# A change to a kernel

A Trainium2 kernel in Tile for eight cores. Each change is traced through the code before it is run; then its result is given, and at the end why.

## The inputs

From the reference program:

~~~python
D_MODEL = 1024
BATCH = 1
SEQ = 256
DEPTH = 2
N_MIXERS = 2
N_MOBA_LAYERS = (DEPTH + 1) // 2
N_DIFF_LAYERS = DEPTH // 2
MOBA_HEAD_DIM = 64
MOBA_HEADS = D_MODEL // MOBA_HEAD_DIM
MOBA_BLOCK = 256
MOBA_TOPK = 3
MOBA_Q_CHUNK = 16
DIFF_HEAD_DIM = 64
DIFF_HEADS = D_MODEL // (2 * DIFF_HEAD_DIM)
DIFF_Q_BLOCK = 128
D_FF = 4 * D_MODEL
ROPE_THETA = 500000.0
MOBA_ROT = MOBA_HEAD_DIM // 4
DIFF_ROT = DIFF_HEAD_DIM // 4
DEEPNORM_ALPHA = (2.0 * DEPTH) ** 0.25
DEEPNORM_BETA = (8.0 * DEPTH) ** -0.25
LN_EPS = 1e-5
SUBLN_EPS = 1e-5
ADA_SCALE = 0.1
NEG_INF = -1e30
kernel_name = "moba_diffattn_deepnorm_adaln_hybrid"
_drawn_inputs = setup_float32
def setup_float32(seed: int = 0) -> dict:
    key = jax.random.key(0)
    ks = jax.random.split(key, 20)
    D = D_MODEL
    nrm = lambda k, shape: jax.random.normal(k, shape, dtype=jnp.float32)
    in_col_scale = jnp.concatenate([jnp.ones((2 * D,), jnp.float32),
                                    jnp.full((D,), DEEPNORM_BETA, jnp.float32)])
    return {
        "x": nrm(ks[0], (BATCH, SEQ, D)),
        "c": nrm(ks[1], (BATCH, D)),
        "moba_w_in": nrm(ks[2], (N_MOBA_LAYERS, D, 3 * D)) * D ** -0.5 * in_col_scale,
        "moba_w_out": nrm(ks[3], (N_MOBA_LAYERS, D, D)) * D ** -0.5 * DEEPNORM_BETA,
        "diff_w_in": nrm(ks[4], (N_DIFF_LAYERS, D, 3 * D)) * D ** -0.5 * in_col_scale,
        "diff_w_out": nrm(ks[5], (N_DIFF_LAYERS, D, D)) * D ** -0.5 * DEEPNORM_BETA,
        "diff_lam_q1": nrm(ks[6], (N_DIFF_LAYERS, DIFF_HEAD_DIM)) * 0.1,
        "diff_lam_k1": nrm(ks[7], (N_DIFF_LAYERS, DIFF_HEAD_DIM)) * 0.1,
        "diff_lam_q2": nrm(ks[8], (N_DIFF_LAYERS, DIFF_HEAD_DIM)) * 0.1,
        "diff_lam_k2": nrm(ks[9], (N_DIFF_LAYERS, DIFF_HEAD_DIM)) * 0.1,
        "diff_subln_g": 1.0 + 0.02 * nrm(ks[10], (N_DIFF_LAYERS, 2 * DIFF_HEAD_DIM)),
        "ada_w": nrm(ks[11], (DEPTH, D, 6 * D)) * D ** -0.5 * ADA_SCALE,
        "ada_b": 0.02 * nrm(ks[12], (DEPTH, 6 * D)),
        "ln_g": 1.0 + 0.02 * nrm(ks[13], (DEPTH, 2, D)),
        "ln_b": 0.02 * nrm(ks[14], (DEPTH, 2, D)),
        "mlp_w_up": nrm(ks[15], (DEPTH, D, D_FF)) * D ** -0.5,
        "mlp_w_down": nrm(ks[16], (DEPTH, D_FF, D)) * D_FF ** -0.5 * DEEPNORM_BETA,
    }
def setup_float32(seed=0):
    import zlib
    import numpy as np
    out = dict(_drawn_inputs(seed))
    spreads = {}
    factors = {'diff_lam_q1': 200.0, 'diff_lam_k1': 3.524, 'diff_lam_k2': 200.0, 'diff_subln_g': 22.343}
    for name, (base, spread) in spreads.items():
        noise = np.random.default_rng([zlib.crc32(name.encode()), seed]).standard_normal(out[name].shape)
        drawn = base * np.exp(spread * noise) if base else spread * noise
        out[name] = __import__('jax').numpy.asarray(drawn.astype(out[name].dtype))
    for name, factor in factors.items():
        out[name] = (out[name] * factor).astype(out[name].dtype)
    return out
def setup_inputs():
    return {k: jnp.asarray(v).astype(jnp.bfloat16) for k, v in setup_float32(0).items()}
~~~

## The kernel

This version passes the check below. Parts that the changes do not touch are left out, as marked.

~~~python
import math
import numpy as np
import ml_dtypes
import concourse.bass as bass
from concourse import mybir
BF = mybir.dt.bfloat16
F32 = mybir.dt.float32
AF = mybir.ActivationFunctionType
OP = mybir.AluOpType
AX = mybir.AxisListType
D, SEQ, NC = 1024, 256, 8
ALPHA = 4.0 ** 0.25
EPS = 1e-5
LAM_INIT = 0.8 - 0.6 * math.exp(-0.3)
ALL8 = ("core_a", "core_b", "hbm")
def input_shard_spec():
    return {
        "c": (None, ALL8),
        "ada_w": (None, ALL8, None),
        "moba_w_out": (None, ALL8, None),
        "diff_w_out": (None, ALL8, None),
        "mlp_w_up": (None, None, ALL8),
# ... lines 23 to 27 left out
    ident = np.eye(128, dtype=np.float32)
# ... lines 29 to 34 left out
    tri = np.where(np.arange(128)[None, :] <= p[:, None], 0.0, -1e30).astype(np.float32)
    zero = np.zeros((128, 128), np.float32)
    mask = np.concatenate([zero, tri], 1)
# ... lines 38 to 48 left out
    small = np.concatenate([ident, rot, mask], 1).astype(ml_dtypes.bfloat16)
    return small, tab.astype(ml_dtypes.bfloat16)
def kernel(tc, ins, outs):
# ... lines 52 to 57 left out
    SYNC = mybir.DependencyInfo(mybir.DependencyClass.Sync, mybir.DependencyReason.DATA)
    V, S, PE, G = nc.vector, nc.scalar, nc.tensor, nc.gpsimd
    import contextlib
    ctx = contextlib.ExitStack()
    with ctx:
# ... lines 63 to 66 left out
        def sb(shape, dt, name, tag=None):
            return wp.tile(shape, dt, name=name, tag=tag or name)
        def ps(shape=(128, 512), dt=F32):
            return pp.tile(list(shape), dt, name="ps", tag="ps")
        warm_in = sb([128, 512], BF, "warm_in")
        V.memset(warm_in[:], 1.0)
        warm_out = pw.tile([128, 512], F32, name="warm")
        def warm(n):
            for _ in range(n):
                PE.matmul(warm_out[:], lhsT=warm_in[:, 0:128], rhs=warm_in[:], start=True, stop=True)
        ccol = sb([128, 1], BF, "ccol")
        S.dma_start(out=ccol[:], in_=ins["c"][0, :].rearrange("(p x) -> p x", x=1))
        small = sb([128, 512], BF, "small")
        S.dma_start(out=small[:, 0:256], in_=small_d[:, 0:256])
        S.preload_act_table_set("natural_log_exp_and_others")
        ada_w = ins["ada_w"]
        ADA = [(0, 0, 16), (0, 16, 8), (0, 24, 24), (1, 0, 24), (1, 24, 24)]
        ADN = [n for _, _, n in ADA]
        ada = [sb([128, n * 128], BF, f"ada{i}") for i, n in enumerate(ADN)]
        def load_ada(i, pieces=1):
            l, o, n = ADA[i]
            w = n * 128 // pieces
            return [nc.sync.dma_start(out=ada[i][:, j * w:(j + 1) * w], in_=ada_w[l, :, o * 128 + j * w:o * 128 + (j + 1) * w])
                    for j in range(pieces)]
# ... lines 91 to 93 left out
        wqkv = [sb([128, 8, 384], BF, f"wqkv{l}") for l in range(2)]
        def load_wqkv(l, js, ks=None):
            w = ins["moba_w_in" if l == 0 else "diff_w_in"]
            r = []
            for j in js:
                for k in ks or (0,):
                    kk = slice(k, k + 4) if ks else slice(0, 8)
                    src = w[0, :, bass.ds(pid * 128 + j * 1024, 128)].rearrange("(k p) n -> p k n", p=128)[:, kk, :]
                    r.append(nc.sync.dma_start(out=wqkv[l][:, kk, j * 128:(j + 1) * 128], in_=src))
            return r
        wout = [sb([128, 1024], BF, f"wout{l}") for l in range(2)]
        wup = [sb([128, 8, 512], BF, f"wup{l}") for l in range(2)]
        wdn = [sb([128, 4, 1024], BF, f"wdn{l}") for l in range(2)]
        def load_wout(l):
            w = ins["moba_w_out" if l == 0 else "diff_w_out"]
            return [nc.sync.dma_start(out=wout[l][:], in_=w[0, :, :])]
        def load_wup(l, ks):
            src = ins["mlp_w_up"][l, :, :].rearrange("(k p) n -> p k n", p=128)
            return [nc.sync.dma_start(out=wup[l][:, k:k + 4, :], in_=src[:, k:k + 4, :]) for k in ks]
        def load_wdn(l, ks=(0, 2), n=2):
            src = ins["mlp_w_down"][l, :, :].rearrange("(k p) n -> p k n", p=128)
            return [nc.sync.dma_start(out=wdn[l][:, k:k + n, :], in_=src[:, k:k + n, :]) for k in ks]
        xrow = sb([128, 2, 1024], BF, "xrow")
        for i in range(2):
            nc.sync.dma_start(out=xrow[:, i, :], in_=ins["x"][0, i * 128:(i + 1) * 128, :])
        load_wqkv(0, (0,), (0,))
        brow = sb([96, 128], BF, "brow")
        G.dma_start(out=brow[:], in_=ins["ada_b"].rearrange("l (t p) -> (l t) p", p=128))
        lrow = sb([65, 128], BF, "lrow")
        b8 = sb([8, 128], BF, "b8")
        lamr = sb([1, 4, 64], BF, "lamr")
        def load_rows():
            d = nc.sync.dma_start
            r = [d(out=lrow[0:32, :], in_=ins["ln_g"].rearrange("l i (t p) -> (l i t) p", p=128)),
                 d(out=lrow[32:64, :], in_=ins["ln_b"].rearrange("l i (t p) -> (l i t) p", p=128)),
                 d(out=b8[:], in_=ins["ln_b"][1, 1, :].rearrange("(t p) -> t p", p=128)),
                 d(out=lrow[64:65, :], in_=ins["diff_subln_g"][:, :])]
            for j, nm in enumerate(["diff_lam_q1", "diff_lam_k1", "diff_lam_q2", "diff_lam_k2"]):
                r.append(d(out=lamr[:, j, :], in_=ins[nm][:, :]))
            return r
        tab = sb([128, 512], BF, "tab")
        ident = small[:, 0:128]
        rot = small[:, 128:256]
        mask = (small[:, 384:512], small[:, 256:512])
        modE = [sb([128, 8, n], F32, f"modE{i}") for i, n in enumerate(ADN)]
        modM = [sb([128, n], F32, f"modM{i}") for i, n in enumerate(ADN)]
# ... lines 140 to 149 left out
        sel = sb([8, 128], BF, "sel")
# ... lines 151 to 154 left out
        with tc.collective(replica_groups=group, shared_outs=[t[:] for t in shared], sems=len(shared)) as cc:
            semof = dict(zip([id(t) for t in shared], cc.sems))
            def exchange(dst, src, **pat):
                s = semof[id(dst)]
                inc = cc.remote_dma_broadcast_einops(dst[:], src, remote_sem=s, **pat)
                trig = cc.last_trigger
                cc.wait_inc(s, inc, acquire=[dst[:]])
                return trig
            def gather(dst, src):
                return exchange(dst, src, repeat="R p f -> S p R f")
            def after(insts, trig):
                for i in insts:
                    tc.add_manual_dep(i.ins, trig.ins.name, SYNC, reason="load behind exchange")
            cT = sb([128, 1], BF, "cT")
            def gemv_mm(i, acc):
                for t in range(ADN[i]):
                    m = PE.matmul(acc[:, t:t + 1], lhsT=ada[i][:, t * 128:(t + 1) * 128], rhs=cT[:], start=True, stop=True)
                return m
            def gemv_send(i, acc, copy=V.tensor_copy):
                last = copy(modM[i][:], acc[:, 0:ADN[i]])
                gather(modE[i], modM[i][:])
                return last
            vecT = sb([128, 161], F32, "vecT")
            vec1 = sb([128, 96], F32, "vec1")
            md = [sb([128, n], F32, f"md{i}") for i, n in enumerate(ADN)]
            def mod_sum(i):
                V.tensor_reduce(md[i][:], modE[i][:].rearrange("p r n -> p n r"), AX.X, OP.add)
                o = ADA[i][0] * 48 + ADA[i][1]
                V.tensor_tensor(md[i][:], md[i][:], vec1[:, o:o + ADN[i]], OP.add)
            gateT = [md[1][:, 0:8]] + [md[i][:, 16:24] for i in (2, 3, 4)]
            lnT = vecT[:, 96:160].rearrange("p (b l i t) -> p b l i t", b=2, l=2, i=2)
            lnA = sb([128, 64], F32, "lnA")
            fold = [None, None, None, (lnT[:, 0, 1, 1, :], lnT[:, 1, 1, 1, :])]
            def fold_vec(i, e=V):
                l, n = i // 2, i % 2
                m = md[i + 2]
                a, b = sb([128, 8], F32, f"fa{i}"), sb([128, 8], F32, f"fb{i}")
                e.tensor_tensor(a[:], m[:, 8:16], lnT[:, 0, l, n, :], OP.mult)
                e.tensor_tensor(b[:], m[:, 8:16], lnT[:, 1, l, n, :], OP.mult)
                bb = sb([128, 8], BF, f"fbb{i}")
                e.tensor_tensor(bb[:], b[:], m[:, 0:8], OP.add)
                fold[i] = (a[:], bb[:])
            def bias_up(i):
                l = i // 2
                pb = ps()
                for m in range(4):
                    for k in range(8):
                        PE.matmul(pb[:, m:m + 1], lhsT=wup[l][:, k, m * 128:(m + 1) * 128], rhs=fold[i][1][:, k:k + 1],
                                  start=(m == 0 and k == 0), stop=(m == 3 and k == 7))
                bup[l] = sb([128, 4], F32, f"bup{l}")
                S.copy(bup[l][:], pb[:, 0:4])
            def bias_qkv():
                pb, pr = ps(), ps()
                for j in range(2):
# ... lines 209 to 219 left out
            def close_sum(i, t):
                pz = ps()
                for k in range(8):
                    PE.matmul(pz[:, 0:128], lhsT=ident, rhs=yE[i][t][:, k, :], start=(k == 0), stop=(k == 7))
                return pz
            resid = [None, None]
            def bc(x):
                return x.rearrange("p (c x) -> p c x", x=1).broadcast_to([128, 8, 16])
            def bp(x):
                return x.rearrange("p (x q) -> p x q", x=1).broadcast_to([128, 8, 16])
            def cp(x):
                return x.rearrange("p (c q) -> p c q", c=8)
            class Own:
                pass
            def close_z(i, t, pz):
                q = Own()
                q.f = lambda name, n=128, dt=F32: sb([128, n], dt, f"{name}{i}{t}", f"{name}{t}")
                q.zz = sb([128, 8, 2, 16], BF, f"zz{i}{t}", f"zz{t}")
                q.z = q.zz[:, :, 0, :]
                V.tensor_tensor(q.z, cp(pz[:, 0:128]), cp(resid[t]), OP.add)
                V.tensor_tensor(q.zz[:, :, 1, :], q.z, q.z, OP.mult)
                q.zA = q.f("zA")
                G.tensor_tensor(cp(q.zA[:]), q.z, bc(fold[i][0]), OP.mult)
                return q
            def close_stats(i, t, q):
                q.p = ps()
                for c in range(8):
                    PE.matmul(q.p[:, 0:32], lhsT=onesd[:], rhs=q.zz[:, c].rearrange("p a b -> p (a b)"), start=(c == 0), stop=(c == 7))
            def close_n(i, t, q, e):
                m, nv, w = q.f("m", 16), q.f("nv", 16), q.f("w")
                q.m, q.nv = m, nv
                V.tensor_copy(m[:], q.p[:, 0:16])
                V.tensor_tensor(nv[:], q.p[:, 0:16], m[:], OP.mult)
                V.tensor_tensor(nv[:], nv[:], q.p[:, 16:32], OP.subtract)
                S.activation(nv[:], nv[:], AF.Ln, bias=epsT[:], scale=-1.0)
                S.activation(nv[:], nv[:], AF.Exp, scale=-0.5)
                e.tensor_tensor(cp(w[:]), bc(fold[i][0]), bp(m[:]), OP.mult)
                e.tensor_tensor(q.zA[:], q.zA[:], w[:], OP.subtract)
            def close_h(i, t, q):
                hS = q.f("hS", 128, BF)
                last = V.tensor_tensor(cp(hS[:]), cp(q.zA[:]), bp(q.nv[:]), OP.mult)
                if i == 3:
                    PE.matmul(q.po[:, 0:128], lhsT=hS[:], rhs=ident, start=False, stop=True)
                    oS = q.f("oS", 128, BF)
                    last = S.copy(oS[:], q.po[:, 0:128])
                    exchange(fE[t], oS[:], repeat="R (o p) f -> S (R p) (o f)", sizes={"o": 8, "p": 16})
                elif i == 1:
                    exchange(hE[i][t], hS[:], repeat="R f (o p) -> S f (o R p)", sizes={"o": 8, "p": 16})
                else:
                    exchange(hE[i][t], hS[:], repeat="R f x -> S f (R x)")
                return last
            def residual(i, t, q, e=G):
                xn = q.f("xn")
                e.tensor_tensor(cp(xn[:]), q.z, bp(q.m[:]), OP.subtract)
                e.tensor_tensor(cp(xn[:]), cp(xn[:]), bp(q.nv[:]), OP.mult)
                e.tensor_tensor(cp(xn[:]), cp(xn[:]), bc(lnA[:, i * 8:i * 8 + 8]), OP.mult)
                e.tensor_tensor(cp(xn[:]), cp(xn[:]), bc(lnA[:, 32 + i * 8:40 + i * 8]), OP.add)
                resid[t] = xn[:]
            def y_send(i, t, y):
                exchange(yE[i][t], y[:].rearrange("p s c q -> p s (c q)"), rearrange="R p S f -> S p R f")
            def h_of(i, t):
                if i == 1:
                    return lambda k: hE[i][t][:, k * 128:(k + 1) * 128]
                v = hE[i][t][:].rearrange("p (r c q) -> p r c q", r=8, c=8)
                return lambda k: v[:, :, k, :]
            def y_evac(i, y, c, n, p, act):
                if act:
                    for x in range(n):
# ... lines 288 to 294 left out
            def y_tile(i, t):
                return sb([128, 8, 8, 16], BF, f"y{i}{t}", f"y{t}")
            TB = [[tab[:, t * 256 + j * 128:t * 256 + (j + 1) * 128].rearrange("p (o b) -> p o b", o=1).broadcast_to([128, 2, 128])
# ... lines 298 to 300 left out
            def qk_main(l, h, at, j):
                if j == 0:
                    at.p = ps()
                ks = order if l == 0 else range(8)
                for k in ks:
                    PE.matmul(at.p[:, j * 128:(j + 1) * 128], lhsT=wqkv[l][:, k, j * 128:(j + 1) * 128], rhs=h(k),
                              start=(j == 0 and k == ks[0]), stop=(j == 1 and k == ks[7]))
            def v_main(l, h, at):
                at.pv = ps()[:, 0:128]
                for k in range(8):
                    PE.matmul(at.pv, lhsT=h(k), rhs=wqkv[l][:, k, 256:384], start=(k == 0), stop=(l == 0 and k == 7))
                if l:
                    PE.matmul(at.pv, lhsT=oneb[:], rhs=bv[:], start=False, stop=True)
            def qk_copy(l, t, at):
                at.qk = sb([128, 256], BF, f"qk{l}{t}", f"qk{t}")
                if l == 0:
                    S.activation(at.qk[:, 0:128], at.p[:, 0:128], AF.Copy, scale=0.125)
                    S.copy(at.qk[:, 128:256], at.p[:, 128:256])
                else:
                    S.activation(at.qk[:, 0:128], at.p[:, 0:128], AF.Identity, bias=bqk[:, 0:1], scale=0.125)
                    S.activation(at.qk[:, 128:256], at.p[:, 128:256], AF.Identity, bias=bqk[:, 1:2])
            def v_copy(l, t, at):
                at.v = sb([128, 128], BF, f"v{l}{t}")
                S.copy(at.v[:], at.pv)
            def rope_mm(at):
                at.pr = ps()
                PE.matmul(at.pr[:, 0:256], lhsT=rot, rhs=at.qk[:], start=True, stop=True)
            def rope_dve(l, t, at):
                t1 = sb([128, 256], BF, f"rt1{l}{t}", f"rt1{t}")
                t2 = sb([128, 256], BF, f"rt2{l}{t}", f"rt2{t}")
                at.r = sb([128, 256], BF, f"qkr{l}{t}", f"qkr{t}")
                two = lambda x: x.rearrange("p (a b) -> p a b", a=2)
                V.tensor_tensor(two(t1[:]), two(at.qk[:]), TB[t][0], OP.mult)
                V.tensor_tensor(two(t2[:]), two(at.pr[:, 0:256]), TB[t][1], OP.mult)
                V.tensor_tensor(at.r[:], t1[:], t2[:], OP.add)
            def mask_mm(t, at):
                at.s = [ps(), ps()]
                for h in range(2):
                    PE.matmul(at.s[h][:, 0:128 * (t + 1)], lhsT=ident, rhs=mask[t], start=True, stop=False)
            def scores(t, at, ats):
                n = t + 1
                for h in range(2):
                    hp = slice(h * 64, h * 64 + 64)
                    for j in range(n):
                        PE.matmul(at.s[h][:, j * 128:(j + 1) * 128], lhsT=at.r[hp, 0:128], rhs=ats[j].r[hp, 128:256],
                                  start=False, stop=(j == n - 1))
            def rowmax(l, t, at):
                at.nm = [sb([128, 1], F32, f"nm{l}{t}{h}") for h in range(2)]
                for h in range(2):
                    V.tensor_reduce(at.nm[h][:], at.s[h][:, 0:128 * (t + 1)], AX.X, OP.max, negate=True)
            def exps(l, t, at):
                w = 128 * (t + 1)
                at.P = [sb([128, w], BF, f"P{l}{t}{h}", f"P{t}{h}") for h in range(2)]
                at.rs = [sb([128, 1], F32, f"rs{l}{t}{h}") for h in range(2)]
                for h in range(2):
                    S.activation(at.P[h][:], at.s[h][:, 0:w], AF.Exp, bias=at.nm[h][:],
                                 accum_out=at.rs[h][:])
            def diags(l, t, at, e=V):
                at.dg = []
                for h in range(2):
                    ri = sb([128, 1], F32, f"ri{l}{t}{h}")
                    V.reciprocal(ri[:], at.rs[h][:])
                    dg = sb([128, 128], BF, f"dg{l}{t}{h}", f"dg{t}{h}")
                    if l == 0:
                        e.tensor_scalar(dg[:], ident, ri[:], None, OP.mult)
                    else:
                        e.tensor_scalar(dg[:], ident, ri[:], lamT[:, 5 + h:6 + h], OP.mult, OP.mult)
                    at.dg.append(dg)
            def transp(l, t, at):
                n = t + 1
                at.t = [ps() for _ in range(2 if l == 0 else n)]
                for h in range(2):
                    for j in range(n):
                        a = at.P[h][:, j * 128:(j + 1) * 128]
                        if l == 0:
                            PE.matmul(at.t[h][:, j * 128:(j + 1) * 128], lhsT=a, rhs=at.dg[h][:], start=True, stop=True)
                        else:
                            PE.matmul(at.t[j][:, 0:128], lhsT=a, rhs=at.dg[h][:], start=(h == 0), stop=(h == 1))
            def t_copy(l, t, at, act=False):
                w = 128 * (t + 1) if l == 0 else 128
                at.pT = [sb([128, w], BF, f"pT{l}{t}{x}", f"pT{t}{x}") for x in range(len(at.t))]
                first = (S.copy if act else V.tensor_copy)(at.pT[0][:], at.t[0][:, 0:w])
                if len(at.t) > 1:
                    S.copy(at.pT[1][:], at.t[1][:, 0:w])
                return first
            def pv(l, t, at, ats):
                n = t + 1
                at.o = ps()
                if l == 0:
                    for h in range(2):
                        hp = slice(h * 64, h * 64 + 64)
                        for j in range(n):
                            PE.matmul(at.o[hp, 0:128], lhsT=ats[j].v[:, hp], rhs=at.pT[h][:, j * 128:(j + 1) * 128],
                                      start=(j == 0), stop=(j == n - 1))
                else:
                    for j in range(n):
                        PE.matmul(at.o[:, 0:128], lhsT=ats[j].v[:], rhs=at.pT[j][:], start=(j == 0), stop=(j == n - 1))
            def o_sq(t, at):
                osq = sb([128, 128], BF, f"osq{t}")
                S.activation(osq[:], at.o[:, 0:128], AF.Square)
                at.pm = ps()
                PE.matmul(at.pm[:, 0:128], lhsT=onesr[:], rhs=osq[:], start=True, stop=True)
            def o_root(t, at):
                at.rr = sb([128, 128], F32, f"rr{t}")
                S.activation(at.rr[:], at.pm[:, 0:128], AF.Ln, bias=lamT[:, 7:8])
                S.activation(at.rr[:], at.rr[:], AF.Exp, scale=-0.5)
            def o_fin(l, t, at):
                oT = sb([128, 128], BF, f"oT{l}{t}")
                if l == 0:
                    V.tensor_copy(oT[:], at.o[:, 0:128])
                else:
                    V.scalar_tensor_tensor(oT[:], at.o[:, 0:128], subg[:], at.rr[:], OP.mult, OP.mult)
                at.oT = oT
            def oproj(l, t, at):
                at.y = []
                for c, n in ((0, 3), (3, 3), (6, 2)):
                    p = ps()
                    for x in range(n):
                        PE.matmul(p[:, x * 128:(x + 1) * 128], lhsT=wout[l][:, (c + x) * 128:(c + x + 1) * 128], rhs=at.oT[:],
                                  start=True, stop=True)
                    at.y.append((c, n, p))
            def oproj_out(l, t, at, mid=lambda: None):
                y = y_tile(2 * l, t)
                c, n, p = at.y[1]
                y_evac(2 * l, y, c, 2, p, True)
                y_evac(2 * l, y, *at.y[0], False)
                mid()
                y_evac(2 * l, y, c + 2, 1, p[:, 256:384], True)
                last = y_evac(2 * l, y, *at.y[2], False)
                y_send(2 * l, t, y)
                return last
            def up(l, t, h, pu, ms):
                for m in ms:
                    for k in range(8):
                        PE.matmul(pu[m // 2][:, m % 2 * 128:(m % 2 + 1) * 128], lhsT=wup[l][:, k, m * 128:(m + 1) * 128],
                                  rhs=h(k), start=(m % 2 == 0 and k == 0), stop=(m % 2 == 1 and k == 7))
# ... lines 437 to 448 left out
            DOWN = ((0, 2, False), (2, 2, True), (4, 2, False), (6, 1, True), (7, 1, False))
# ... lines 450 to 461 left out
            V.tensor_scalar(cx[:], cx[:], 1.0, None, OP.add)
            V.reciprocal(cx[:], cx[:])
            V.tensor_tensor(cT[:], cx[:], ccol[:], OP.mult)
            pt = ps([128, 1024], BF)
            PE.transpose(pt[:, 0:96], brow[:], ident[0:96, 0:96])
            V.tensor_copy(vecT[:, 0:96], pt[:, 0:96])
            three = lambda x: x.rearrange("p (a b) -> p a b", b=24)
            G.tensor_copy(three(vec1[:])[:, :, 0:8], three(vecT[:, 0:96])[:, :, 0:8])
            G.tensor_scalar(three(vec1[:])[:, :, 8:24], three(vecT[:, 0:96])[:, :, 8:24], 1.0, None, OP.add)
            load_rows()
            acc0 = ps()
            m0 = gemv_mm(0, acc0)
            first = load_wqkv(0, (0,), (4,)) + load_wqkv(0, (1,))
            first.append(nc.sync.dma_start(out=tab[:], in_=tab_d[:, :]))
            first.append(nc.sync.dma_start(out=small[:, 256:512], in_=small_d[:, 256:512]))
            first += load_wqkv(0, (2,)) + load_ada(1) + load_wout(0) + load_wup(0, (0,))
            after(first, m0)
            gemv_send(0, acc0)
            warm(2)
            px = [ps([128, 1024], BF) for _ in range(3)]
            order = (0, 1, 2, 3, 5, 6, 4, 7)
            def xt(k):
                b, o = (0, k) if k < 4 else (1, 0) if k == 4 else (2, k - 5)
                return px[b][:, o * 256:(o + 1) * 256]
            for i in range(2):
                for k in order:
                    PE.transpose(xt(k)[:, i * 128:(i + 1) * 128], xrow[:, i, k * 128:(k + 1) * 128], ident)
            lamT = sb([128, 8], F32, "lamT")
            subg = sb([128, 1], F32, "subg")
            lams = sb([1, 2], F32, "lams")
            def lam_exp():
                lamp = sb([1, 2, 64], F32, "lamp")
                V.tensor_tensor(lamp[:, 0, :], lamr[:, 0, :], lamr[:, 1, :], OP.mult)
                V.tensor_tensor(lamp[:, 1, :], lamr[:, 2, :], lamr[:, 3, :], OP.mult)
                V.tensor_reduce(lams[:], lamp[:], AX.X, OP.add)
                S.activation(lams[:], lams[:], AF.Exp)
            def lam_mm():
                at = ps()
                PE.matmul(at[:, 0:2], lhsT=one1[:], rhs=lams[:], start=True, stop=True)
                return at
            def lam_rest(at):
                S.copy(lamT[:, 0:2], at[:, 0:2])
                G.tensor_tensor(lamT[:, 2:3], lamT[:, 0:1], lamT[:, 1:2], OP.subtract)
                G.tensor_scalar(lamT[:, 2:3], lamT[:, 2:3], LAM_INIT, None, OP.add)
                G.tensor_scalar(lamT[:, 3:4], lamT[:, 2:3], -1.0, None, OP.mult)
                V.scalar_tensor_tensor(lamT[:, 4:5], lamT[:, 2:3], 1.0, lamT[:, 3:4], OP.max, OP.max)
                V.reciprocal(lamT[:, 5:6], lamT[:, 4:5])
                G.tensor_tensor(lamT[:, 6:7], lamT[:, 3:4], lamT[:, 5:6], OP.mult)
                G.tensor_tensor(lamT[:, 7:8], lamT[:, 5:6], lamT[:, 5:6], OP.mult)
                G.tensor_scalar(lamT[:, 7:8], lamT[:, 7:8], EPS, None, OP.mult)
            pl = ps([128, 1024], BF)
            PE.transpose(pl[:, 0:65], lrow[:], ident[0:65, 0:65])
            mod_sum(0)
            warm(1)
            hT = sb([128, 8, 256], BF, "hT")
            for k in order:
                if k > 4:
                    S.activation(hT[:, k, :], xt(k), AF.Identity, bias=md[0][:, k:k + 1], scale=md[0][:, 8 + k:9 + k])
                else:
                    V.tensor_scalar(hT[:, k, :], xt(k), md[0][:, 8 + k:9 + k], md[0][:, k:k + 1], OP.mult, OP.add)
            xO = sb([128, 2, 128], F32, "xO")
            for t in range(2):
                for b, (k, n) in enumerate(((0, 4), (4, 1), (5, 3))):
                    V.tensor_scalar(cp(xO[:, t, :])[:, k:k + n, :],
                                    px[b][:, 0:n * 256].rearrange("p (k i q) -> p k i q", k=n, i=2)[:, :, t, bass.ds(pidv * 16, 16)],
                                    ALPHA, None, OP.mult)
                resid[t] = xO[:, t, :]
            lam_exp()
            V.tensor_copy(vecT[:, 96:161], pl[:, 0:65])
            V.tensor_scalar(subg[:], vecT[:, 160:161], 1.0 - LAM_INIT, None, OP.mult)
            G.tensor_scalar(lnA[:], vecT[:, 96:160], ALPHA, None, OP.mult)
            V.tensor_copy(sel[:].rearrange("p (c q) -> p c q", c=8),
                          small[0:8, 0:8].rearrange("p (c x) -> p c x", x=1).broadcast_to([8, 8, 16]))
            h0 = [lambda k, t=t: hT[:, k, t * 128:(t + 1) * 128] for t in range(2)]
            A, B = Att(), Att()
            for j in range(2):
                qk_main(0, h0[0], A, j)
                qk_main(0, h0[1], B, j)
            qk_copy(0, 0, A)
            pl = lam_mm()
            rope_mm(A)
            mask_mm(0, A)
            rope_dve(0, 0, A)
            qk_copy(0, 1, B)
            rope_mm(B)
            scores(0, A, [A])
            acc = ps()
            gemv_mm(1, acc)
            after(load_ada(2, 2) + load_wup(0, (4,)), gemv_send(1, acc, S.copy))
            rowmax(0, 0, A)
            exps(0, 0, A)
            rope_dve(0, 1, B)
            v_main(0, h0[0], A)
            v_main(0, h0[1], B)
            mask_mm(1, B)
            scores(1, B, [A, B])
            v_copy(0, 0, A)
            v_copy(0, 1, B)
            diags(0, 0, A)
            warm(1)
            transp(0, 0, A)
            warm(1)
            t_copy(0, 0, A, True)
            mod_sum(1)
            lam_rest(pl)
            rowmax(0, 1, B)
            pv(0, 0, A, [A])
            exps(0, 1, B)
            warm(1)
            o_fin(0, 0, A)
            oproj(0, 0, A)
            diags(0, 1, B)
            transp(0, 1, B)
            acc = ps()
            gemv_mm(2, acc)
            oproj_out(0, 0, A, lambda: t_copy(0, 1, B, True))
            gemv_send(2, acc, S.copy)
            pv(0, 1, B, [A, B])
            warm(1)
            o_fin(0, 1, B)
            oproj(0, 1, B)
            after(load_wdn(0, (0,)), oproj_out(0, 1, B))
            mod_sum(2)
            fold_vec(0, G)
            def close(i, fill, gated, bias=lambda: None):
                pz0 = close_sum(i, 0)
                warm(fill[0])
                q0 = close_z(i, 0, pz0)
                close_stats(i, 0, q0)
                warm(fill[3])
                pz1 = close_sum(i, 1)
                warm(fill[1])
                close_n(i, 0, q0, G)
                q1 = close_z(i, 1, pz1)
                close_stats(i, 1, q1)
                if i == 3:
                    for q in (q0, q1):
                        q.po = ps()
                        PE.matmul(q.po[:, 0:128], lhsT=sel[:], rhs=b8[:], start=True, stop=False)
                last = close_h(i, 0, q0)
                after(gated[0](), last)
                close_n(i, 1, q1, V)
                bias()
                warm(fill[2])
                last = close_h(i, 1, q1)
                after(gated[1](), last)
                if i == 3:
                    return last
                residual(i, 0, q0)
                residual(i, 1, q1)
            def none():
                return []
            def mlp(i, l, mid, mid2, gated):
                h = [h_of(i, t) for t in range(2)]
                pA, pB = [ps(), ps()], [ps(), ps()]
                up(l, 0, h[0], pA, (0, 1, 2, 3))
                aA = relu_sq(l, 0, pA)
                up(l, 1, h[1], pB, (0, 1))
                yA, yB = y_tile(i + 1, 0), y_tile(i + 1, 1)
                down(l, 0, aA, yA, slice(0, 2))
                up(l, 1, h[1], pB, (2, 3))
                aB = relu_sq(l, 1, pB)
                down(l, 0, aA, yA, slice(2, 5))
                mid()
                y_send(i + 1, 0, yA)
                down(l, 1, aB, yB, slice(0, 2))
                mid2()
                last = down(l, 1, aB, yB, slice(2, 5))
                y_send(i + 1, 1, yB)
                after(gated(), last)
            def mid0():
                acc = ps()
                gemv_mm(3, acc)
                gemv_send(3, acc, S.copy)
            close(0, (3, 2, 4, 3), (lambda: load_wdn(0, (2,), 1), lambda: load_wdn(0, (3,), 1) + load_ada(3, 2) + load_wqkv(1, (0, 1))),
                  lambda: bias_up(0))
            mlp(0, 0, mid0, lambda: mod_sum(3), lambda: load_wqkv(1, (2,)))
            fold_vec(1, G)
            close(1, (2, 2, 4, 0), (none, lambda: load_ada(4, 2) + load_wout(1) + load_wup(1, (0, 4)) + load_wdn(1)), bias_qkv)
            A, B = Att(), Att()
            h1 = [h_of(1, t) for t in range(2)]
            for j in range(2):
                qk_main(1, h1[0], A, j)
            qk_copy(1, 0, A)
            rope_mm(A)
            mask_mm(0, A)
            rope_dve(1, 0, A)
            for j in range(2):
# ... lines 650 to 655 left out
            mask_mm(1, B)
            v_main(1, h1[0], A)
            rope_dve(1, 1, B)
            v_copy(1, 0, A)
            scores(1, B, [A, B])
            v_main(1, h1[1], B)
            diags(1, 0, A)
            rowmax(1, 1, B)
            transp(1, 0, A)
            warm(2)
            A.pT = [sb([128, 128], BF, "pT100", "pT00")]
            S.copy(A.pT[0][:], A.t[0][:, 0:128])
            pv(1, 0, A, [A])
            exps(1, 1, B)
            acc = ps()
            gemv_mm(4, acc)
            v_copy(1, 1, B)
            o_sq(0, A)
            diags(1, 1, B)
            o_root(0, A)
            warm(1)
            transp(1, 1, B)
            t_copy(1, 1, B)
            o_fin(1, 0, A)
            warm(1)
            pv(1, 1, B, [A, B])
            gemv_send(4, acc)
            oproj(1, 0, A)
            o_sq(1, B)
            o_root(1, B)
            oproj_out(1, 0, A, lambda: o_fin(1, 1, B))
            warm(1)
            oproj(1, 1, B)
            oproj_out(1, 1, B)
            mod_sum(4)
            fold_vec(2, G)
            warm(3)
            close(2, (2, 2, 2, 0), (none, none), lambda: bias_up(2))
            mlp(2, 1, none, none, none)
            warm(3)
            last = close(3, (0, 0, 0, 0), (none, none))
            for t in range(2):
                o = nc.sync.dma_start(out=out[0, t * 128:(t + 1) * 128, :], in_=fE[t][:])
                if t == 0:
                    after([o], last)
~~~

## The check

Each version is built for the chip and then run in the instruction-level simulator with its race detector on. The run must end, and the outputs must be finite and agree with the reference within bounds. A version can fail by a data race, a semaphore race, a deadlock, NaN or inf, wrong values, a read of memory that it has not written, or a refusal by the build. The simulator fills memory that was never written with NaN and refuses most reads of bytes that still belong to an earlier tile. Tile gives a tile its slot at its first write; tiles of one tag take their slots in the order in which the code first writes them, while other ready work may be reordered; a deadlock over slots is found when the kernel is built.

## Change 1, to the kernel above

~~~diff
--- before.py
+++ after.py
@@ -107,9 +107,9 @@
         def load_wout(l):
             w = ins["moba_w_out" if l == 0 else "diff_w_out"]
             return [nc.sync.dma_start(out=wout[l][:], in_=w[0, :, :])]
-        def load_wup(l, ks):
+        def load_wup(l, ks, n=4):
             src = ins["mlp_w_up"][l, :, :].rearrange("(k p) n -> p k n", p=128)
-            return [nc.sync.dma_start(out=wup[l][:, k:k + 4, :], in_=src[:, k:k + 4, :]) for k in ks]
+            return [nc.sync.dma_start(out=wup[l][:, k:k + n, :], in_=src[:, k:k + n, :]) for k in ks]
         def load_wdn(l, ks=(0, 2), n=2):
             src = ins["mlp_w_down"][l, :, :].rearrange("(k p) n -> p k n", p=128)
             return [nc.sync.dma_start(out=wdn[l][:, k:k + n, :], in_=src[:, k:k + n, :]) for k in ks]
@@ -119,7 +119,8 @@
         load_wqkv(0, (0,), (0,))
         brow = sb([96, 128], BF, "brow")
         G.dma_start(out=brow[:], in_=ins["ada_b"].rearrange("l (t p) -> (l t) p", p=128))
-        lrow = sb([65, 128], BF, "lrow")
+        lrow = sb([64, 128], BF, "lrow")
+        subc = sb([128, 1], BF, "subc")
         b8 = sb([8, 128], BF, "b8")
         lamr = sb([1, 4, 64], BF, "lamr")
         def load_rows():
@@ -127,7 +128,7 @@
             r = [d(out=lrow[0:32, :], in_=ins["ln_g"].rearrange("l i (t p) -> (l i t) p", p=128)),
                  d(out=lrow[32:64, :], in_=ins["ln_b"].rearrange("l i (t p) -> (l i t) p", p=128)),
                  d(out=b8[:], in_=ins["ln_b"][1, 1, :].rearrange("(t p) -> t p", p=128)),
-                 d(out=lrow[64:65, :], in_=ins["diff_subln_g"][:, :])]
+                 d(out=subc[:], in_=ins["diff_subln_g"][0, :].rearrange("(p x) -> p x", x=1))]
             for j, nm in enumerate(["diff_lam_q1", "diff_lam_k1", "diff_lam_q2", "diff_lam_k2"]):
                 r.append(d(out=lamr[:, j, :], in_=ins[nm][:, :]))
             return r
@@ -237,10 +238,11 @@
                 q.zz = sb([128, 8, 2, 16], BF, f"zz{i}{t}", f"zz{t}")
                 q.z = q.zz[:, :, 0, :]
                 V.tensor_tensor(q.z, cp(pz[:, 0:128]), cp(resid[t]), OP.add)
+                return q
+            def close_sq(i, q):
                 V.tensor_tensor(q.zz[:, :, 1, :], q.z, q.z, OP.mult)
                 q.zA = q.f("zA")
                 G.tensor_tensor(cp(q.zA[:]), q.z, bc(fold[i][0]), OP.mult)
-                return q
             def close_stats(i, t, q):
                 q.p = ps()
                 for c in range(8):
@@ -344,6 +346,54 @@
                     for j in range(n):
                         PE.matmul(at.s[h][:, j * 128:(j + 1) * 128], lhsT=at.r[hp, 0:128], rhs=ats[j].r[hp, 128:256],
                                   start=False, stop=(j == n - 1))
+            tri = mask[0]
+            def mask0(t, at):
+                n = t + 1
+                at.s = ps()
+                at.st = [ps()] if t == 0 else [ps(), ps()]
+                two = lambda x: x.rearrange("p (h q) -> p h q", h=1).broadcast_to([128, 2, 128])
+                sv = at.s[:, 0:2 * n * 128].rearrange("p (h x) -> p h x", h=2)[:, :, t * 128:n * 128]
+                PE.matmul(sv, lhsT=ident, rhs=two(tri), start=True, stop=False)
+                if t == 0:
+                    PE.matmul(at.st[0][:, 0:256].rearrange("p (h q) -> p h q", h=2), lhsT=tri, rhs=two(ident), start=True, stop=False)
+                else:
+                    for h in range(2):
+                        PE.matmul(at.st[h][:, 128:256], lhsT=tri, rhs=ident, start=True, stop=False)
+            def st_of(t, at, h):
+                return at.st[0][:, h * 128:(h + 1) * 128] if t == 0 else at.st[h][:, 0:256]
+            def scores0(t, at, ats):
+                n = t + 1
+                for j in range(n):
+                    for h in range(2):
+                        hp = slice(h * 64, h * 64 + 64)
+                        PE.matmul(at.s[:, (h * n + j) * 128:(h * n + j + 1) * 128], lhsT=at.r[hp, 0:128], rhs=ats[j].r[hp, 128:256],
+                                  start=False, stop=(j == n - 1 and h == 1))
+                for j in range(n):
+                    for h in range(2):
+                        hp = slice(h * 64, h * 64 + 64)
+                        PE.matmul(st_of(t, at, h)[:, j * 128:(j + 1) * 128], lhsT=ats[j].r[hp, 128:256], rhs=at.r[hp, 0:128],
+                                  start=False, stop=False)
+            def rowmax0(t, at):
+                n = t + 1
+                at.nm = sb([128, 2], BF, f"nmx{t}")
+                for h, k in ((0, 2),) if t == 0 else ((0, 1), (1, 1)):
+                    V.tensor_reduce(at.nm[:, h:h + k], at.s[:, h * n * 128:(h + k) * n * 128].rearrange("p (h x) -> p h x", h=k),
+                                    AX.X, OP.max, negate=True)
+            def exps0(t, at):
+                n = t + 1
+                at.pT = []
+                for h in range(2):
+                    PE.matmul(st_of(t, at, h).rearrange("p (j q) -> p j q", j=n), lhsT=at.nm[:, h:h + 1].broadcast_to([128, 128]),
+                              rhs=ident.rearrange("p (j q) -> p j q", j=1).broadcast_to([128, n, 128]), start=False, stop=(t == 1 or h == 1))
+                if t == 0:
+                    e = sb([128, 256], BF, "e00")
+                    S.activation(e[:], at.st[0][:, 0:256], AF.Exp)
+                    at.pT = [e[:, 0:128], e[:, 128:256]]
+                else:
+                    for h in range(2):
+                        e = sb([128, 256], BF, f"e01{h}")
+                        S.activation(e[:], at.st[h][:, 0:256], AF.Exp)
+                        at.pT.append(e[:])
             def rowmax(l, t, at):
                 at.nm = [sb([128, 1], F32, f"nm{l}{t}{h}") for h in range(2)]
                 for h in range(2):
@@ -361,30 +411,28 @@
                     ri = sb([128, 1], F32, f"ri{l}{t}{h}")
                     V.reciprocal(ri[:], at.rs[h][:])
                     dg = sb([128, 128], BF, f"dg{l}{t}{h}", f"dg{t}{h}")
-                    if l == 0:
-                        e.tensor_scalar(dg[:], ident, ri[:], None, OP.mult)
-                    else:
-                        e.tensor_scalar(dg[:], ident, ri[:], lamT[:, 5 + h:6 + h], OP.mult, OP.mult)
+                    e.tensor_scalar(dg[:], ident, ri[:], lamT[:, 5 + h:6 + h], OP.mult, OP.mult)
                     at.dg.append(dg)
-            def transp(l, t, at):
-                n = t + 1
-                at.t = [ps() for _ in range(2 if l == 0 else n)]
+            def transp(t, at):
+                at.t = [ps() for _ in range(t + 1)]
                 for h in range(2):
-                    for j in range(n):
-                        a = at.P[h][:, j * 128:(j + 1) * 128]
-                        if l == 0:
-                            PE.matmul(at.t[h][:, j * 128:(j + 1) * 128], lhsT=a, rhs=at.dg[h][:], start=True, stop=True)
-                        else:
-                            PE.matmul(at.t[j][:, 0:128], lhsT=a, rhs=at.dg[h][:], start=(h == 0), stop=(h == 1))
-            def t_copy(l, t, at, act=False):
-                w = 128 * (t + 1) if l == 0 else 128
-                at.pT = [sb([128, w], BF, f"pT{l}{t}{x}", f"pT{t}{x}") for x in range(len(at.t))]
-                first = (S.copy if act else V.tensor_copy)(at.pT[0][:], at.t[0][:, 0:w])
-                if len(at.t) > 1:
-                    S.copy(at.pT[1][:], at.t[1][:, 0:w])
-                return first
+                    for j in range(t + 1):
+                        PE.matmul(at.t[j][:, 0:128], lhsT=at.P[h][:, j * 128:(j + 1) * 128], rhs=at.dg[h][:],
+                                  start=(h == 0), stop=(h == 1))
+            def t_copy(t, at):
+                at.pT = [sb([128, 128], BF, f"pT{t}{x}") for x in range(t + 1)]
+                if t:
+                    V.tensor_copy(at.pT[0][:], at.t[0][:, 0:128])
+                S.copy(at.pT[t][:], at.t[t][:, 0:128])
             def pv(l, t, at, ats):
                 n = t + 1
+                if l == 0:
+                    at.rs = ps()
+                    for h in range(2):
+                        hp = slice(h * 64, h * 64 + 64)
+                        for j in range(n):
+                            PE.matmul(at.rs[hp, 0:128], lhsT=warm_in[:, 0:64], rhs=at.pT[h][:, j * 128:(j + 1) * 128],
+                                      start=(j == 0), stop=(j == n - 1))
                 at.o = ps()
                 if l == 0:
                     for h in range(2):
@@ -407,7 +455,9 @@
             def o_fin(l, t, at):
                 oT = sb([128, 128], BF, f"oT{l}{t}")
                 if l == 0:
-                    V.tensor_copy(oT[:], at.o[:, 0:128])
+                    ri = sb([128, 128], F32, f"ri{t}")
+                    V.reciprocal(ri[:], at.rs[:, 0:128])
+                    V.tensor_tensor(oT[:], at.o[:, 0:128], ri[:], OP.mult)
                 else:
                     V.scalar_tensor_tensor(oT[:], at.o[:, 0:128], subg[:], at.rr[:], OP.mult, OP.mult)
                 at.oT = oT
@@ -468,13 +518,12 @@
             three = lambda x: x.rearrange("p (a b) -> p a b", b=24)
             G.tensor_copy(three(vec1[:])[:, :, 0:8], three(vecT[:, 0:96])[:, :, 0:8])
             G.tensor_scalar(three(vec1[:])[:, :, 8:24], three(vecT[:, 0:96])[:, :, 8:24], 1.0, None, OP.add)
-            load_rows()
             acc0 = ps()
             m0 = gemv_mm(0, acc0)
             first = load_wqkv(0, (0,), (4,)) + load_wqkv(0, (1,))
             first.append(nc.sync.dma_start(out=tab[:], in_=tab_d[:, :]))
             first.append(nc.sync.dma_start(out=small[:, 256:512], in_=small_d[:, 256:512]))
-            first += load_wqkv(0, (2,)) + load_ada(1) + load_wout(0) + load_wup(0, (0,))
+            first += load_wqkv(0, (2,)) + load_ada(1) + load_wout(0) + load_wup(0, (0,)) + load_rows()
             after(first, m0)
             gemv_send(0, acc0)
             warm(2)
@@ -501,16 +550,15 @@
                 return at
             def lam_rest(at):
                 S.copy(lamT[:, 0:2], at[:, 0:2])
-                G.tensor_tensor(lamT[:, 2:3], lamT[:, 0:1], lamT[:, 1:2], OP.subtract)
-                G.tensor_scalar(lamT[:, 2:3], lamT[:, 2:3], LAM_INIT, None, OP.add)
-                G.tensor_scalar(lamT[:, 3:4], lamT[:, 2:3], -1.0, None, OP.mult)
+                V.tensor_tensor(lamT[:, 2:3], lamT[:, 0:1], lamT[:, 1:2], OP.subtract)
+                V.tensor_scalar(lamT[:, 2:3], lamT[:, 2:3], LAM_INIT, None, OP.add)
+                V.tensor_scalar(lamT[:, 3:4], lamT[:, 2:3], -1.0, None, OP.mult)
                 V.scalar_tensor_tensor(lamT[:, 4:5], lamT[:, 2:3], 1.0, lamT[:, 3:4], OP.max, OP.max)
                 V.reciprocal(lamT[:, 5:6], lamT[:, 4:5])
-                G.tensor_tensor(lamT[:, 6:7], lamT[:, 3:4], lamT[:, 5:6], OP.mult)
-                G.tensor_tensor(lamT[:, 7:8], lamT[:, 5:6], lamT[:, 5:6], OP.mult)
-                G.tensor_scalar(lamT[:, 7:8], lamT[:, 7:8], EPS, None, OP.mult)
-            pl = ps([128, 1024], BF)
-            PE.transpose(pl[:, 0:65], lrow[:], ident[0:65, 0:65])
+                V.tensor_tensor(lamT[:, 6:7], lamT[:, 3:4], lamT[:, 5:6], OP.mult)
+                V.tensor_tensor(lamT[:, 7:8], lamT[:, 5:6], lamT[:, 5:6], OP.mult)
+                V.tensor_scalar(lamT[:, 7:8], lamT[:, 7:8], EPS, None, OP.mult)
+                V.tensor_scalar(subg[:], subc[:], 1.0 - LAM_INIT, None, OP.mult)
             mod_sum(0)
             warm(1)
             hT = sb([128, 8, 256], BF, "hT")
@@ -526,80 +574,76 @@
                                     px[b][:, 0:n * 256].rearrange("p (k i q) -> p k i q", k=n, i=2)[:, :, t, bass.ds(pidv * 16, 16)],
                                     ALPHA, None, OP.mult)
                 resid[t] = xO[:, t, :]
-            lam_exp()
-            V.tensor_copy(vecT[:, 96:161], pl[:, 0:65])
-            V.tensor_scalar(subg[:], vecT[:, 160:161], 1.0 - LAM_INIT, None, OP.mult)
-            G.tensor_scalar(lnA[:], vecT[:, 96:160], ALPHA, None, OP.mult)
-            V.tensor_copy(sel[:].rearrange("p (c q) -> p c q", c=8),
-                          small[0:8, 0:8].rearrange("p (c x) -> p c x", x=1).broadcast_to([8, 8, 16]))
             h0 = [lambda k, t=t: hT[:, k, t * 128:(t + 1) * 128] for t in range(2)]
             A, B = Att(), Att()
             for j in range(2):
                 qk_main(0, h0[0], A, j)
                 qk_main(0, h0[1], B, j)
             qk_copy(0, 0, A)
-            pl = lam_mm()
             rope_mm(A)
-            mask_mm(0, A)
+            mask0(0, A)
             rope_dve(0, 0, A)
             qk_copy(0, 1, B)
             rope_mm(B)
-            scores(0, A, [A])
+            scores0(0, A, [A])
             acc = ps()
             gemv_mm(1, acc)
-            after(load_ada(2, 2) + load_wup(0, (4,)), gemv_send(1, acc, S.copy))
-            rowmax(0, 0, A)
-            exps(0, 0, A)
+            after(load_ada(2, 2) + load_wup(0, (4,), 2), gemv_send(1, acc, S.copy))
+            rowmax0(0, A)
+            v_main(0, h0[0], A)
             rope_dve(0, 1, B)
-            v_main(0, h0[0], A)
+            exps0(0, A)
+            v_copy(0, 0, A)
             v_main(0, h0[1], B)
-            mask_mm(1, B)
-            scores(1, B, [A, B])
-            v_copy(0, 0, A)
+            mask0(1, B)
+            scores0(1, B, [A, B])
             v_copy(0, 1, B)
-            diags(0, 0, A)
+            pv(0, 0, A, [A])
+            rowmax0(1, B)
+            exps0(1, B)
+            o_fin(0, 0, A)
+            mod_sum(1)
             warm(1)
-            transp(0, 0, A)
+            oproj(0, 0, A)
+            pv(0, 1, B, [A, B])
+            pt = ps([128, 1024], BF)
+            PE.transpose(pt[:, 0:64], lrow[:], ident[0:64, 0:64])
+            after(load_wup(0, (6,), 2), oproj_out(0, 0, A, lambda: o_fin(0, 1, B)))
+            V.tensor_copy(vecT[:, 96:160], pt[:, 0:64])
             warm(1)
-            t_copy(0, 0, A, True)
-            mod_sum(1)
-            lam_rest(pl)
-            rowmax(0, 1, B)
-            pv(0, 0, A, [A])
-            exps(0, 1, B)
-            warm(1)
-            o_fin(0, 0, A)
-            oproj(0, 0, A)
-            diags(0, 1, B)
-            transp(0, 1, B)
+            oproj(0, 1, B)
             acc = ps()
             gemv_mm(2, acc)
-            oproj_out(0, 0, A, lambda: t_copy(0, 1, B, True))
+            after(load_wdn(0, (0,)), oproj_out(0, 1, B))
             gemv_send(2, acc, S.copy)
-            pv(0, 1, B, [A, B])
-            warm(1)
-            o_fin(0, 1, B)
-            oproj(0, 1, B)
-            after(load_wdn(0, (0,)), oproj_out(0, 1, B))
+            G.tensor_scalar(lnA[:], vecT[:, 96:160], ALPHA, None, OP.mult)
             mod_sum(2)
             fold_vec(0, G)
-            def close(i, fill, gated, bias=lambda: None):
+            def close(i, fill, gated, bias=lambda: None, order="zqh"):
                 pz0 = close_sum(i, 0)
                 warm(fill[0])
                 q0 = close_z(i, 0, pz0)
+                close_sq(i, q0)
                 close_stats(i, 0, q0)
                 warm(fill[3])
                 pz1 = close_sum(i, 1)
                 warm(fill[1])
                 close_n(i, 0, q0, G)
-                q1 = close_z(i, 1, pz1)
+                if i == 3:
+                    q0.po = ps()
+                    PE.matmul(q0.po[:, 0:128], lhsT=sel[:], rhs=b8[:], start=True, stop=False)
+                for x in order:
+                    if x == "z":
+                        q1 = close_z(i, 1, pz1)
+                    elif x == "q":
+                        close_sq(i, q1)
+                    else:
+                        last = close_h(i, 0, q0)
+                        after(gated[0](), last)
                 close_stats(i, 1, q1)
                 if i == 3:
-                    for q in (q0, q1):
-                        q.po = ps()
-                        PE.matmul(q.po[:, 0:128], lhsT=sel[:], rhs=b8[:], start=True, stop=False)
-                last = close_h(i, 0, q0)
-                after(gated[0](), last)
+                    q1.po = ps()
+                    PE.matmul(q1.po[:, 0:128], lhsT=sel[:], rhs=b8[:], start=True, stop=False)
                 close_n(i, 1, q1, V)
                 bias()
                 warm(fill[2])
@@ -633,11 +677,15 @@
                 acc = ps()
                 gemv_mm(3, acc)
                 gemv_send(3, acc, S.copy)
-            close(0, (3, 2, 4, 3), (lambda: load_wdn(0, (2,), 1), lambda: load_wdn(0, (3,), 1) + load_ada(3, 2) + load_wqkv(1, (0, 1))),
-                  lambda: bias_up(0))
+            close(0, (3, 2, 2, 1), (lambda: load_wdn(0, (2,), 1), lambda: load_wdn(0, (3,), 1) + load_ada(3, 2) + load_wqkv(1, (0, 1))),
+                  lambda: bias_up(0), "zhq")
+            V.tensor_copy(sel[:].rearrange("p (c q) -> p c q", c=8),
+                          small[0:8, 0:8].rearrange("p (c x) -> p c x", x=1).broadcast_to([8, 8, 16]))
+            lam_exp()
             mlp(0, 0, mid0, lambda: mod_sum(3), lambda: load_wqkv(1, (2,)))
             fold_vec(1, G)
-            close(1, (2, 2, 4, 0), (none, lambda: load_ada(4, 2) + load_wout(1) + load_wup(1, (0, 4)) + load_wdn(1)), bias_qkv)
+            close(1, (2, 2, 4, 0), (none, lambda: load_ada(4, 2) + load_wout(1) + load_wup(1, (0, 4)) + load_wdn(1)), bias_qkv, "hzq")
+            lam_rest(lam_mm())
             A, B = Att(), Att()
             h1 = [h_of(1, t) for t in range(2)]
             for j in range(2):
@@ -661,10 +709,9 @@
             v_main(1, h1[1], B)
             diags(1, 0, A)
             rowmax(1, 1, B)
-            transp(1, 0, A)
+            transp(0, A)
             warm(2)
-            A.pT = [sb([128, 128], BF, "pT100", "pT00")]
-            S.copy(A.pT[0][:], A.t[0][:, 0:128])
+            t_copy(0, A)
             pv(1, 0, A, [A])
             exps(1, 1, B)
             acc = ps()
@@ -674,8 +721,8 @@
             diags(1, 1, B)
             o_root(0, A)
             warm(1)
-            transp(1, 1, B)
-            t_copy(1, 1, B)
+            transp(1, B)
+            t_copy(1, B)
             o_fin(1, 0, A)
             warm(1)
             pv(1, 1, B, [A, B])
@@ -693,7 +740,7 @@
             close(2, (2, 2, 2, 0), (none, none), lambda: bias_up(2))
             mlp(2, 1, none, none, none)
             warm(3)
-            last = close(3, (0, 0, 0, 0), (none, none))
+            last = close(3, (0, 0, 0, 0), (none, none), order="hzq")
             for t in range(2):
                 o = nc.sync.dma_start(out=out[0, t * 128:(t + 1) * 128, :], in_=fE[t][:])
                 if t == 0:
~~~

### Trace

1. The hunks, in order.
- `load_wup` gains `n=4`. It touches chunk ranges of `wup`.
- `lrow` goes from 65 to 64 rows. The new `subc` [128,1] takes `diff_subln_g`.
- `close_z` loses its square and `zA` lines, which become `close_sq`.
- New `mask0`, `st_of`, `scores0`, `rowmax0` and `exps0` serve layer 0. They use PSUM tiles `at.s` and `at.st`, bf16 `nmx{t}`, and `e00`, `e010`, `e011`.
- `diags`, `transp` and `t_copy` become layer 1 only. `pT` names change.
- `pv` for layer 0 gains a PSUM tile `at.rs`. `o_fin` divides by it through F32 `ri{t}`.
- `load_rows` moves behind `m0`. `lam_rest` moves from G to V and writes `subg`. The `lrow` transpose, `lam_exp`, `lam_mm`, `sel` and `lnA` move later.
- The layer 0 schedule is rewritten, and `wup` chunks 4 to 7 load in two halves.
- `close` gains `order` strings, and `q0.po`, `q1.po` are started at separate points.

2. Loads. `load_wup(0,(0,))` writes chunks 0-3, `(4,),2` writes 4-5 and `(6,),2` writes 6-7; layer 1 still uses n=4 with (0,4). All eight chunks are written before `bias_up(0)` reads them. The (6,) load waits on the last evacuation of `oproj_out(0, 0, ...)`, which needs no later load. No cycle appears.

3. `lrow`. Rows 0-31 and 32-63 are loaded, and `PE.transpose(pt[:, 0:64], lrow[:], ident[0:64, 0:64])` reads just those. `vecT[:, 96:160]` is written before `lnA` and `fold_vec(0, G)` read it in the code. Column 160 now has no writer, but its only printed reader became `V.tensor_scalar(subg[:], subc[:], ...)`. `subc` is loaded in `load_rows`. The dependency tracker orders each of these.

4. Lambda. `lam_exp` follows close(0), `lam_rest(lam_mm())` follows close(1), and the first printed layer 1 reader is `diags(1, 0, A)`, with `lamT[:, 5 + h:6 + h]`. `o_root` reads column 7 and `o_fin(1,...)` reads `subg`, both later. The moved ops have SBUF operands, legal on V. `bias_qkv` is partly left out and now runs before `lam_rest`; nothing printed shows it reading `lamT`.

5. `close`. In "zhq" and "hzq" the z letter always precedes q, so `close_sq(i, q1)` has `q1`. `q0.zA` is written by `close_sq(i, q0)` before `close_n(i, 0, q0, G)`. For i=3, `q0.po` is started before `close_h(3, 0, q0)` under "hzq", and `q1.po` before the second `close_h`. `sel` is written after close(0), long before close(3). The parameter named `order` is local to `close`, so `qk_main` still sees the outer tuple.

6. Mask values and PSUM bits. `tri` is `small[:, 384:512]`. With `lhsT=tri, rhs=ident` the output is out[k,q] = tri[q,k], the transposed mask. For t=0 the start write covers columns 0-255 of `at.s` and of `st[0]`. For t=1 it covers columns 128-255 and 384-511 of `at.s`, and 128-255 of each `st[h]`. Are the unmasked columns accumulated onto stale data? The Trainium skill (PSUM) says a first matmul clears the bits of the whole 2 KiB bank over the quadrants written, so `scores0` with `start=False` overwrites columns 0-127 and 256-383. The values come out right.

7. `rowmax0` and `exps0`. For t=0, the input is [128,2,128] and the output [128,2]; for t=1, two reductions each take [128,1,256]. `nm` is the negated maximum in bf16. It is the output of a max and not of a sum, so nothing is accumulated in low precision. `lhsT=at.nm[:, h:h+1].broadcast_to([128, 128])` against `ident` gives out[k,q] = nm[q] for every k. Rounding of the maximum scales numerator and denominator alike, because `at.rs` sums the same `pT` with ones from `warm_in[:, 0:64]`. `o_fin` takes one PSUM tensor, `at.o`, beside SBUF `ri`. Values and operands hold.

8. Row tiles in `scores0`. For h=0 the operands are `at.r[0:64, ...]`, for h=1 `at.r[64:128, ...]`, so K=64 on row groups 0-63 and 64-127. Before the change, `at.s = [ps(), ps()]` gave each h its own bank. Now `at.s = ps()` holds both:
- t=0: h=0 writes columns 0-127, h=1 columns 128-255, next to each other on the queue.
- t=1: j=0,h=0 writes 0-127; j=0,h=1 writes 256-383; j=1,h=0 writes 128-255; j=1,h=1 writes 384-511.

Every output spans partitions 0-127, all four quadrants of one 2 KiB bank. `st_of` for t=0 also returns slices of the one `st[0]` for both h. Only the `st[h]` of t=1 stay one row tile per bank.

9. Does queue order protect these pairs? TensorE starts and completes matmuls in program order, but the page on TensorE says that matmuls on different row groups run concurrently, starting about 4 ns apart, while 128 columns take tens of nanoseconds. The Trainium skill (PSUM) states that different row tiles may not access one bank at the same time, that software must synchronise them, and that such writes to one bank × quadrant raise a collision from four fp32 columns per matmul. These write 128 columns each. No other engine's instruction stands between h=0 and h=1, and Tile adds no semaphore between two TensorE matmuls that write one tile. Disjoint columns do not help, because the unit is bank × quadrant. This is an unordered bank conflict.

10. Does the same shape appear in `pv`? There `at.o[hp, 0:128]` and `at.rs[hp, 0:128]` have K=128 and split on output partitions, so they are column tiles on different quadrants, which may share a bank. The K=8 `sel` matmul and the K=128 `hS` matmul into `q.po` overlap in rows 0-7, so they are not disjoint row tiles. Only `scores0` has the conflict.

11. PSUM slots. At the layer 0 peak, `B.s`, `B.st[0]`, `B.st[1]`, `A.rs` and `A.o` are live together, five banks. B's three are freed by `rowmax0` and `exps0`, which need no further tile; A's two by `o_fin`. Then oproj A holds three, pv B two and the `pt` transpose one, six in all. The evacuations in `oproj_out` release A's three without needing oproj B, and `o_fin(0, 1, B)` in `mid` needs only pv B. The pool's count is in a left-out line, and the order of releases itself contains no cycle. `v_copy(0, 1, B)` after `scores0(1, ...)` needs only `v_main`.

12. Weighing. Layout, masks, bits, moved reads and load gating all close. The one fault found is step 8 with step 9: consecutive K=64 matmuls of two row tiles into one bank, in `scores0(0, A, [A])` first. It is present on every schedule that keeps the two neighbours, with no wait between them. The forecast is a PSUM bank conflict, with the remaining doubt being whether the simulator's detector applies the row-tile rule.

Verdict before the run: it fails with a data race (chance of passing: 40 in 100).

### Result

The version failed with a data race.

~~~text
concourse.bass_interp.WorkerRaceCondition: Worker process crashed during simulation: 1 (exit code 1), 2 (exit code 1), 3 (exit code 1), 4 (exit code 1), 5 (exit code 1), 6 (exit code 1), 7 (exit code 1), 8 (exit code 1)
Worker 1 raised bass_rust.PsumBankConflict: PSUM bank conflict (core 0): PE WRITE(ps_329) and the earlier PE WRITE(ps_329) both use PSUM bank 6, partitions 0-31, and nothing orders them: the earlier instruction is PE instruction #160 and engine PE is only synchronized with PE instructions through #152. PSUM collision: two Tensor Engine matmuls from different row tiles (stationary operands at SBUF partitions 0 and 64, tiling mode 64x128) write the same PSUM bank quadrant (partitions 0-127 and 0-127) without ordering. The PE array runs different row tiles of one tiling mode concurrently; on trn2 [cut]
Prior Instruction I-344 :  PE Matmult out=[dt.float32@ps_329_set:[[512, 128], [1, 128]]] in=[dt.bfloat16@qkr00_335_set+128:[[256, 64], [1, 128]], dt.bfloat16@qkr00_335_set:[[256, 64], [1, 128]]] start_tensor_calc=False stop_tensor_calc=False tile_size=(64, 128) tile_position=(0, 0) ldweights=False  layer=timed_kernel
Current Instruction I-345 :  PE Matmult out=[dt.float32@ps_329_set+128:[[512, 128], [1, 128]]] in=[dt.bfloat16@qkr00_335_set+16512:[[256, 64], [1, 128]], dt.bfloat16@qkr00_335_set+16384:[[256, 64], [1, 128]]] start_tensor_calc=False stop_tensor_calc=True tile_size=(64, 128) tile_position=(64, 0) ldweights=False  update:S[PE_88]+=5 layer=timed_kernel
Prior Instruction Traceback:
File "kernel.py", line 588, in kernel
scores0(0, A, [A])
File "kernel.py", line 369, in scores0
PE.matmul(at.s[:, (h * n + j) * 128:(h * n + j + 1) * 128], lhsT=at.r[hp, 0:128], rhs=ats[j].r[hp, 128:256],
~~~

## Trying a fix

Steps 8 and 9 found this fault. I-344 is the h=0 matmul of `scores0(0, A, [A])` and I-345 the h=1 one, with stationary operands at partitions 0 and 64; both write `ps_329`, bank 6, unordered. `at.s = ps()` and `st[0]` need one bank per head.

~~~diff
--- before.py
+++ after.py
@@ -350,16 +350,12 @@
             def mask0(t, at):
                 n = t + 1
-                at.s = ps()
-                at.st = [ps()] if t == 0 else [ps(), ps()]
-                two = lambda x: x.rearrange("p (h q) -> p h q", h=1).broadcast_to([128, 2, 128])
-                sv = at.s[:, 0:2 * n * 128].rearrange("p (h x) -> p h x", h=2)[:, :, t * 128:n * 128]
-                PE.matmul(sv, lhsT=ident, rhs=two(tri), start=True, stop=False)
-                if t == 0:
-                    PE.matmul(at.st[0][:, 0:256].rearrange("p (h q) -> p h q", h=2), lhsT=tri, rhs=two(ident), start=True, stop=False)
-                else:
-                    for h in range(2):
-                        PE.matmul(at.st[h][:, 128:256], lhsT=tri, rhs=ident, start=True, stop=False)
+                at.s = [ps(), ps()]
+                at.st = [ps(), ps()]
+                for h in range(2):
+                    PE.matmul(at.s[h][:, t * 128:n * 128], lhsT=ident, rhs=tri, start=True, stop=False)
+                for h in range(2):
+                    PE.matmul(at.st[h][:, t * 128:n * 128], lhsT=tri, rhs=ident, start=True, stop=False)
             def st_of(t, at, h):
-                return at.st[0][:, h * 128:(h + 1) * 128] if t == 0 else at.st[h][:, 0:256]
+                return at.st[h][:, 0:(t + 1) * 128]
             def scores0(t, at, ats):
                 n = t + 1
@@ -367,6 +363,6 @@
                     for h in range(2):
                         hp = slice(h * 64, h * 64 + 64)
-                        PE.matmul(at.s[:, (h * n + j) * 128:(h * n + j + 1) * 128], lhsT=at.r[hp, 0:128], rhs=ats[j].r[hp, 128:256],
-                                  start=False, stop=(j == n - 1 and h == 1))
+                        PE.matmul(at.s[h][:, j * 128:(j + 1) * 128], lhsT=at.r[hp, 0:128], rhs=ats[j].r[hp, 128:256],
+                                  start=False, stop=(j == n - 1))
                 for j in range(n):
                     for h in range(2):
@@ -377,7 +373,6 @@
                 n = t + 1
                 at.nm = sb([128, 2], BF, f"nmx{t}")
-                for h, k in ((0, 2),) if t == 0 else ((0, 1), (1, 1)):
-                    V.tensor_reduce(at.nm[:, h:h + k], at.s[:, h * n * 128:(h + k) * n * 128].rearrange("p (h x) -> p h x", h=k),
-                                    AX.X, OP.max, negate=True)
+                for h in range(2):
+                    V.tensor_reduce(at.nm[:, h:h + 1], at.s[h][:, 0:n * 128], AX.X, OP.max, negate=True)
             def exps0(t, at):
                 n = t + 1
@@ -385,14 +380,9 @@
                 for h in range(2):
                     PE.matmul(st_of(t, at, h).rearrange("p (j q) -> p j q", j=n), lhsT=at.nm[:, h:h + 1].broadcast_to([128, 128]),
-                              rhs=ident.rearrange("p (j q) -> p j q", j=1).broadcast_to([128, n, 128]), start=False, stop=(t == 1 or h == 1))
-                if t == 0:
-                    e = sb([128, 256], BF, "e00")
-                    S.activation(e[:], at.st[0][:, 0:256], AF.Exp)
-                    at.pT = [e[:, 0:128], e[:, 128:256]]
-                else:
-                    for h in range(2):
-                        e = sb([128, 256], BF, f"e01{h}")
-                        S.activation(e[:], at.st[h][:, 0:256], AF.Exp)
-                        at.pT.append(e[:])
+                              rhs=ident.rearrange("p (j q) -> p j q", j=1).broadcast_to([128, n, 128]), start=False, stop=True)
+                for h in range(2):
+                    e = sb([128, n * 128], BF, f"e0{t}{h}")
+                    S.activation(e[:], st_of(t, at, h), AF.Exp)
+                    at.pT.append(e[:])
             def rowmax(l, t, at):
                 at.nm = [sb([128, 1], F32, f"nm{l}{t}{h}") for h in range(2)]
~~~

Each head now has its own score bank and its own transposed-score bank, so the two 64-row tiles never write one bank; masks, sums and exponentials keep their values. The risk is PSUM slots: `B.p`, `A.pr` and four tiles of A make six around `mask0(0, A)`, and four of B with `A.rs` and `A.o` make six later. A hidden fault in the later reordered code remains possible. Chance of passing: 82 in 100.

The patched version passed the check.

The pass confirms that one bank per head in `at.s` and `at.st` cures the fault; the patched version was not run on a chip. It is no added wait. It gives up the change's score tiles shared by both heads, `at.s` for t=0 and t=1 and `st[0]` for t=0. With them go the broadcast mask matmuls and, for t=0, the single maximum over both heads and the single 256-column exponential. The halves for `at.s` and `at.st` were not run apart, so the latter's need is not proven by a run.

## Why change 1 failed

The deciding rule is in both the message and the Trainium skill's PSUM page: different row tiles of one tiling mode may not write one bank quadrant unless software orders them. The kernel before the change had `at.s = [ps(), ps()]`, a bank for each head, and needed no such order. A chip would be harmed: the page reports collision error 1004 from four fp32 columns per matmul, and these write 128.

The trace in hindsight. The forecast was right, and steps 8 and 9 decided it. Step 12's open doubt, "whether the simulator's detector applies the row-tile rule", is settled: it does.

Step 11 is false in one place: it calls five banks "the layer 0 peak" and then itself counts six (oproj A 3, pv B 2, `pt` 1), so five is not the peak. Its claim that the releases hold no cycle is borne out, since a deadlock over slots is found when the kernel is built and the failing version was built and reached the simulator. The patched version, which takes four banks per mask call, was built too. Step 4 rests partly on the lines of `bias_qkv` that are left out; the patched version's pass bears out its verdict.

To carry over. When a change merges per-head PSUM tiles into one, check whether matmuls that only queue order separates take operands from different start partitions (here 0 and 64) with K below 128. Where such row tiles of one tiling mode write the same bank quadrant with no ordering, they conflict even with disjoint columns; separate banks, as here, or an ordering cure it.
